# A change to a kernel

A Trainium2 kernel in raw Bass. Each change is traced through the code before it is run; then its result is given, and at the end why.

## The inputs

From the reference program:

~~~python
D_MODEL = 1024
BATCH = 1
SEQ = 512
DEPTH = 2
DEC_BATCH = 8
DEC_SEQ = 1
PAST_LEN = 2048
PAGE_SIZE = 128
N_MIXERS = 2
N_NSA_LAYERS = (DEPTH + 1) // 2
N_GLA_LAYERS = DEPTH // 2
NSA_HEADS = 16
NSA_HEAD_DIM = D_MODEL // NSA_HEADS
NSA_KV_HEADS = 4
NSA_GROUP = NSA_HEADS // NSA_KV_HEADS
NSA_Q_COLS = NSA_HEADS * NSA_HEAD_DIM
NSA_KV_COLS = 2 * NSA_KV_HEADS * NSA_HEAD_DIM
NSA_GATE_OFF = NSA_Q_COLS + 3 * NSA_KV_COLS
NSA_PROJ = NSA_GATE_OFF + 3 * NSA_HEADS
CMP_BLK = 64
SEL_BLK = 64
N_SEL = 16
WINDOW = 512
WIN_Q_BLK = 128
SEL_Q_BLK = 32
ATTN_SCALE = NSA_HEAD_DIM ** -0.5
ROPE_THETA = 10000.0
NEG_INF = -1e30
SEL_FORCE = 1e4
GLA_HEADS = 4
GLA_DK = D_MODEL // 2
GLA_DV = D_MODEL
GLA_DK_HEAD = GLA_DK // GLA_HEADS
GLA_DV_HEAD = GLA_DV // GLA_HEADS
GLA_RANK = 16
GLA_TAU = 16.0
GLA_CHUNK = 32
GLA_SCALE = GLA_DK_HEAD ** -0.5
GLA_PROJ = 2 * GLA_DK + 2 * GLA_DV + GLA_RANK
D_FF = -(-8 * D_MODEL // (3 * 256)) * 256
DN_ALPHA = (2.0 * DEPTH) ** 0.25
~~~

The reference program's inputs, by name, type and shape:

~~~text
x_prompt: float32 [1, 512, 1024]
x_sample: float32 [8, 1, 1024]
cache_cmp_kv: float32 [1, 160, 128, 2, 4, 64]
cache_slc_kv: float32 [1, 160, 128, 2, 4, 64]
cache_win_kv: float32 [1, 8, 512, 2, 4, 64]
state_gla: float32 [1, 8, 4, 128, 256]
page_table: int32 [8, 16]
nsa_w_in: float32 [1, 1024, 2608]
nsa_b_gate: float32 [1, 48]
nsa_pe_cmp: float32 [1, 64, 2, 64]
nsa_w_cmp1: float32 [1, 64, 2, 64, 64]
nsa_w_cmp2: float32 [1, 2, 64, 64]
nsa_w_out: float32 [1, 1024, 1024]
gla_w_in: float32 [1, 1024, 3088]
gla_w_gate2: float32 [1, 16, 512]
gla_b_gate2: float32 [1, 512]
gla_norm_g: float32 [1, 1024]
gla_w_out: float32 [1, 1024, 1024]
ffn_w_gu: float32 [2, 1024, 5632]
ffn_w_down: float32 [2, 2816, 1024]
ln_g: float32 [2, 2, 1024]
ln_b: float32 [2, 2, 1024]
~~~

## The kernel

This version passes the check below. Parts that the changes do not touch are left out, as marked.

~~~python
from collections import namedtuple
from contextlib import ExitStack
import numpy as np
import concourse.bass as bass
from concourse import mybir
ALU = mybir.AluOpType
ACT = mybir.ActivationFunctionType
AX = mybir.AxisListType
F32 = mybir.dt.float32
F32R = mybir.dt.float32r
I32 = mybir.dt.int32
BF16 = mybir.dt.bfloat16
U32 = mybir.dt.uint32
P = 128
D_MODEL = 1024
KT = D_MODEL // P
SEQ = 512
TILES = SEQ // P
NB = 8
NTOK = SEQ + NB
HALF = NTOK // 2
ROWS = [P] * TILES + [NB]
# ... lines 23 to 27 left out
G = 4
R = 4
D = 64
# ... lines 31 to 42 left out
GH = 4
# ... lines 44 to 47 left out
VECS = VEC_Z + 4
# ... lines 49 to 52 left out
        self.eng, self.sem, self.n = eng, sem, 0
# ... lines 54 to 57 left out
class Semaphores:
    def __init__(self, nc):
        self.nc, self.all = nc, []
    def new(self, name):
        self.all.append(self.nc.alloc_semaphore(name))
# ... lines 63 to 69 left out
def phase_project(nc, io, ps, xT, X, S, cst):
    RAWS, SLOTS = RAW, 3
    SPREAD0 = 5
    NT = len(ROWS)
# ... lines 74 to 81 left out
    with ExitStack() as ctx:
        def sb(name, shape, dt=F32):
            return ctx.enter_context(nc.sbuf_tensor(name, shape, dt))
        def sem(name):
            return cst["sems"].new(name)
# ... lines 87 to 99 left out
        x_in = [sem("x_in%d" % t) for t in range(NT)]
# ... lines 101 to 141 left out
        def _(sp):
# ... lines 143 to 145 left out
            for u in range(NU):
# ... lines 147 to 155 left out
                if u == SPREAD0 - 1:
                    sp.wait_ge(pt_in, 16)
                    for hf in range(2):
                        sp.dma_start(S["rows0"][64 * hf:64 * hf + 64, 32], io["nsa_pe_cmp"][0, :, 0, :].unsqueeze(1)
                                     .to_broadcast([BLK, G, D])).then_inc(cst["rows0_in"], 16)
# ... lines 161 to 180 left out
        def _(pool):
            pool.dma_start(rope[:], io["ropeT_tab"]).then_inc(tab_in, 16)
            pool.dma_start(swap[:], io["swap_tab"]).then_inc(tab_in, 16)
            pool.dma_start(pt[:], io["page_table"].rearrange("b p -> (b p)").unsqueeze(0)).then_inc(pt_in, 16)
            pool.dma_start(bg[:], io["nsa_b_gate"][0:1, :].to_broadcast([P, 48])).then_inc(tab_in, 16)
            nc.gpsimd.memset(S["qz"][:], 0.0).then_inc(qz_zero, 1)
            def take_low(u):
                pool.wait_ge(high_done, u + 1)
                nc.gpsimd.tensor_tensor(low[:, u % SLOTS], raw[:, u % RAWS], high[:, u % SLOTS].bitcast(F32),
                                        ALU.subtract).then_inc(low_done, 1)
            def x_low(n):
# ... lines 192 to 194 left out
                nc.gpsimd.tensor_tensor(X[1][part], xT[part], X[0][part].bitcast(F32), ALU.subtract).then_inc(xl_done, 1)
# ... lines 196 to 211 left out
        def _(pe):
# ... lines 213 to 224 left out
            def swap_halves(i):
                pe.wait_ge(raw_done, ROPED[i] + 1)
                if i == 0:
                    pe.wait_ge(tab_in, 48)
                    pe.wait_ge(xT_done, 2 * NT)
# ... lines 230 to 248 left out
            for u in range(NU):
                pe.wait_ge(low_done, u + 1)
                if u == 0:
                    pe.wait_ge(xl_done, 2 * NT)
# ... lines 253 to 276 left out
        def _(act):
            def round_high(u):
# ... lines 279 to 281 left out
                nc.scalar.copy(high[:, u % SLOTS], raw[:, u % RAWS]).then_inc(high_done, 1)
            def naturals(br):
                for t in (1, 3):
                    act.wait_ge(nat_done, br * NT + t + 1)
# ... lines 286 to 290 left out
            for n in range(2 * NT):
# ... lines 292 to 294 left out
                nc.scalar.copy(X[0][part], xT[part]).then_inc(xh_done, 1)
            for u in range(1, SLOTS):
                round_high(u)
            for u in range(NU):
# ... lines 299 to 304 left out
                if b >= 1 and f >= 2:
                    act.wait_ge(nat_done, NT * b)
                nc.scalar.copy(halves(target(u)), ps[:, 2 * (u % 2):2 * (u % 2) + 2, 0:HALF]).then_inc(raw_done, 1)
# ... lines 308 to 317 left out
        def _(dve):
# ... lines 319 to 324 left out
            def naturals(br):
                for t in (0, 2, 4):
                    dve.wait_ge(nat_done, br * NT + t + 1)
                    take_natural(nc.vector.tensor_copy, br, t, nat_dve)
            def rotate(i):
# ... lines 330 to 336 left out
                nc.vector.tensor_tensor(roped(ROPED[i]), by_sin[:, i % 2], by_cos[:, i % 2], ALU.add).then_inc(rope_done, 1)
# ... lines 338 to 344 left out
            nc.vector.tensor_tensor(gpre[:, 0:TILES, :], pg[:, 0:TILES, :], bg[:].unsqueeze(1).to_broadcast([P, TILES, 48]),
                                    ALU.add).then_inc(gate_pre, 1)
            nc.vector.tensor_tensor(gpre[0:NB, TILES, :], pg[0:NB, TILES, :], bg[0:NB, :], ALU.add).then_inc(gate_pre, 1)
# ... lines 348 to 364 left out
def phase_compress(nc, io, ps, S, cst):
    QP = 32
    SHARE = (0, 13, 23, QP)
    PARTS = NB * PAGES // QP
    EXTRA = TILES
    COLS = QP * G
    XC = EXTRA * G
    NALL = NB * PAGES * G + XC
# ... lines 373 to 376 left out
    with ExitStack() as ctx:
        def sb(name, shape, dt=F32):
            return ctx.enter_context(nc.sbuf_tensor(name, shape, dt))
        def sem(name):
            return cst["sems"].new(name)
        rows = (S["rows0"], sb("rows", [P, QP + EXTRA, G, D]))
# ... lines 383 to 387 left out
        MAXC = COLS + XC
        other, pre, sig = (nc.alloc_sbuf_tensor_at("c_" + n, [P, 2, MAXC], F32,
                                                   offset=cst["raw_at"] + 8 * NALL + 8 * MAXC * i)
# ... lines 391 to 421 left out
        def _(pool):
            for n, (c, p) in enumerate(UN):
                if n:
                    load_part(pool, n, 2, rows_sw)
                if n and p == 0:
                    for hf in range(2):
                        pool.dma_start(rows[n % 2][64 * hf:64 * hf + 64, QP], io["nsa_pe_cmp"][0, :, c, :].unsqueeze(1)
                                       .to_broadcast([BLK, G, D])).then_inc(ex_in, 16)
# ... lines 430 to 444 left out
        def _(dve):
            for n, (c, p) in enumerate(UN):
# ... lines 447 to 456 left out
                if p == 0:
                    nc.vector.tensor_copy(other[own, 0, COLS:COLS + 1], bank[far, 0, COLS:COLS + 1]).then_inc(bias_done, 1)
                    dve.wait_ge(bias_done, 2 * c + 1)
                    nc.vector.tensor_tensor(pe_bias[own], bank[own, 0, COLS:COLS + 1], other[own, 0, COLS:COLS + 1],
                                            ALU.add).then_inc(bias_done, 1)
# ... lines 462 to 466 left out
                nc.vector.scalar_tensor_tensor(out=pre[own, :, 0:k], in0=bank[own, :, 0:k], scalar=pe_bias[own],
                                               in1=other[own, :, 0:k], op0=ALU.add, op1=ALU.add).then_inc(pre_done, 1)
# ... lines 469 to 479 left out
        def _(pe):
            for n, (c, p) in enumerate(UN):
# ... lines 482 to 492 left out
                for d in range(D // 2):
                    for far in range(2):
                        for hf in range(2):
                            half = slice(64 * hf, 64 * hf + 64)
# ... lines 497 to 502 left out
            for hf in range(2):
                for c in range(2):
                    half = slice(64 * c, 64 * c + 64)
# ... lines 506 to 510 left out
def phase_cmp_attention(nc, io, ps, S, cst):
# ... lines 512 to 515 left out
    with ExitStack() as ctx:
        def sb(name, shape, dt=F32):
            return ctx.enter_context(nc.sbuf_tensor(name, shape, dt))
        def sem(name):
            return cst["sems"].new(name)
# ... lines 521 to 576 left out
        def _(pe):
# ... lines 578 to 582 left out
            nc.tensor.transpose(ps[0:TILES * G, 7, 0:P], S["ckT"][:, 1, COLS:COLS + TILES * G],
                                cst["ident"][:]).then_inc(vp_done, 1)
# ... lines 585 to 627 left out
        def _(act):
# ... lines 629 to 637 left out
            nc.scalar.copy(vn[:], ps[:, 7, :].rearrange("p (c q) -> p c q", c=4)).then_inc(pT2_ready, 1)
# ... lines 639 to 641 left out
            nc.scalar.copy(pT[:], ps[:, 5, :].rearrange("p (t q) -> p t q", t=TILES)).then_inc(pT_ready, 1)
        @block.vector
        def _(dve):
# ... lines 645 to 674 left out
            nc.vector.tensor_tensor(sp_[:], sp_[:], mx[:].unsqueeze(2).to_broadcast([P, NP4, NPB]),
                                    ALU.subtract).then_inc(e_ready, 1)
# ... lines 677 to 706 left out
def phase_attention(nc, io, ps, X, S, cst, next_units):
# ... lines 708 to 757 left out
    ORDER = []
# ... lines 759 to 771 left out
        kind, n, f = step
# ... lines 773 to 777 left out
    with ExitStack() as ctx:
        def sb(name, shape, dt=F32):
            return ctx.enter_context(nc.sbuf_tensor(name, shape, dt))
        def sem(name):
            return cst["sems"].new(name)
# ... lines 783 to 803 left out
        at = S["qT_at"] + NPG * P * 4
# ... lines 805 to 852 left out
        def _(sp):
            sp.dma_start(pt[:], io["page_table"].rearrange("b p -> (b p)").unsqueeze(0)).then_inc(pt_in, 16)
# ... lines 855 to 882 left out
        def _(pe):
# ... lines 884 to 968 left out
                        ins = nc.tensor.transpose(ps[:, at, u * P:(u + 1) * P], sc[:, q, k:k + P], cst["ident"][:])
# ... lines 970 to 972 left out
                        ins = nc.tensor.transpose(ps[0:NB, at, br * P:(br + 1) * P], pn[:, q, br, :], cst["ident"][:])
# ... lines 974 to 996 left out
            def back(q):
                pe.wait_ge(acc_ready, 2 * (q + 1))
                nc.tensor.transpose(ps[:, fill(("back", q, 0)), 0:P], acc[:, q].rearrange("p u d -> p (u d)"),
                                    cst["ident"][:]).then_inc(fill_done, 1)
# ... lines 1001 to 1045 left out
        def _(act):
# ... lines 1047 to 1056 left out
            def out_high(n):
                p, t, _ = UN[n]
                act.wait_ge(ppv_done, n + 1)
                nc.scalar.copy(X[0][:, p, t * P:(t + 1) * P], ps[:, OUT, 0:P]).then_inc(o_high, 1)
# ... lines 1061 to 1078 left out
        def _(dve):
# ... lines 1080 to 1096 left out
            def out_low(n):
# ... lines 1098 to 1100 left out
                nc.vector.tensor_tensor(X[1][part], ps[:, OUT, 0:P], X[0][part].bitcast(F32), ALU.subtract).then_inc(o_done, 1)
            def keep_scores(i):
# ... lines 1103 to 1105 left out
                if s < SUB_S:
                    m = S["selneg"][:, q, 4 * s:4 * s + 4].unsqueeze(2).to_broadcast([P, 4, BLK])
                    nc.vector.tensor_tensor(sc[:, q, s * KW:(s + 1) * KW].rearrange("h (n l) -> h n l", l=BLK),
                                            src.rearrange("h (n l) -> h n l", l=BLK), m, ALU.add).then_inc(sc_out, 1)
# ... lines 1110 to 1124 left out
            def take_out(q):
# ... lines 1126 to 1130 left out
                for br in range(2):
                    nc.vector.tensor_tensor(og[:, br], ps[:, SAMPLE, br * 256:br * 256 + 256]
                                            .rearrange("h (g d) -> h g d", g=G),
                                            gm[:].unsqueeze(2).to_broadcast([P, G, D]), ALU.mult).then_inc(og_done, 1)
# ... lines 1135 to 1162 left out
            nc.vector.tensor_copy(unit[:], cst["ident"][:]).then_inc(above_ready, 1)
# ... lines 1164 to 1169 left out
            nc.vector.tensor_reduce(gq[:], own_gates[:], AX.X, ALU.add).then_inc(gq_ready, 1)
# ... lines 1171 to 1217 left out
        self.kind = kinds
# ... lines 1219 to 1241 left out
def phase_trunk(nc, io, ps, cst, name, xT, X, H, stages, bounds, store, early=0, cast=0, moved=None, then=None):
# ... lines 1243 to 1248 left out
    with ExitStack() as ctx:
        def sb(n, shape, dt=F32):
            return ctx.enter_context(nc.sbuf_tensor(n + "_" + name, shape, dt))
        def sem(n):
            return cst["sems"].new(n + "_" + name)
# ... lines 1254 to 1321 left out
        def _(pool):
            def take_low(u):
                k = units[u].kc
                pool.wait_ge(high_done, u + 1 - cast)
                nc.gpsimd.tensor_tensor(low(u)[:, 0:k], raw[:, u % RAW, 0:k], high(u)[:, 0:k].bitcast(F32),
                                        ALU.subtract).then_inc(low_done, 1)
            for i in range(-1, NPASS):
                for n in walk.norm_at(i, 5):
# ... lines 1330 to 1332 left out
                    for k in range(KT):
                        pool.wait_ge(xh_done, n * KT + k + 1)
                        nc.gpsimd.tensor_tensor(X[1][:, k, c], xT[:, k, c], X[0][:, k, c].bitcast(F32),
                                                ALU.subtract).then_inc(xl_done, 1)
# ... lines 1337 to 1339 left out
            if then is not None:
                for u in range(AHEAD):
                    pool.wait_ge(cst["pre_high"][then[0]], u + 1)
                    nc.gpsimd.tensor_tensor(cst["w_low"][:, u], raw[:, u], cst["w_high"][:, u].bitcast(F32),
                                            ALU.subtract).then_inc(cst["pre_low"][then[0]], 1)
# ... lines 1345 to 1418 left out
        def _(act):
            def round_high(u):
# ... lines 1421 to 1424 left out
                nc.scalar.copy(high(u)[:, 0:k], raw[:, u % RAW, 0:k]).then_inc(high_done, 1)
# ... lines 1426 to 1431 left out
            def hidden_high(i):
# ... lines 1433 to 1435 left out
                nc.scalar.copy(H[0][:, units[u].m, cols(hf)], h[:, j % 4, 0:width(hf)]).then_inc(hh_done, 1)
            def turned(t):
                n = 2 * t + 1
                act.wait_ge(tr_done, n + 1)
                nc.scalar.copy(store[0:ROWS[t], t, 512:1024], ps[0:ROWS[t], n % 4, :]).then_inc(tr_act, 1)
            for i in range(-1, NPASS):
# ... lines 1442 to 1459 left out
                for n in walk.norm_at(i, 4):
# ... lines 1461 to 1468 left out
                    for k in range(KT):
                        act.wait_ge(normed, n * KT + k + 1)
                        nc.scalar.copy(X[0][:, k, c], xT[:, k, c]).then_inc(xh_done, 1)
            if then is not None:
                for u in range(AHEAD):
                    act.wait_ge(mm_done, walk.end[(last_in(u), 1)] + 1)
                    act.wait_ge(cst["w_in"][then[0]][u], 16)
                    nc.scalar.copy(cst["w_high"][:, u], raw[:, u]).then_inc(cst["pre_high"][then[0]], 1)
# ... lines 1477 to 1480 left out
        def _(dve):
# ... lines 1482 to 1492 left out
            for i, (u, hf) in enumerate(passes):
                t, w, c = units[u], width(hf), cols(hf)
                if t.what == "up":
# ... lines 1496 to 1502 left out
                    nc.vector.tensor_tensor(H[1][:, t.m, c], h[:, j % 4, 0:w], H[0][:, t.m, c].bitcast(F32),
                                            ALU.subtract).then_inc(hl_done, 1)
                elif t.what == "copy":
                    dve.wait_ge(mm_done, i + 1)
                    nc.vector.tensor_copy(t.dst[:, t.m, c], psum(i)).then_inc(out_done, 1)
                elif t.what == "res":
                    dve.wait_ge(mm_done, i + 1)
                    x = xT[:, t.m, c]
                    if t.first:
                        ins = nc.vector.scalar_tensor_tensor(out=x, in0=x, scalar=ALPHA, in1=psum(i), op0=ALU.mult,
                                                             op1=ALU.add)
                    else:
                        ins = nc.vector.tensor_tensor(x, x, psum(i), ALU.add)
                    ins.then_inc(out_done, 1)
                    if t.last and t.m:
# ... lines 1518 to 1520 left out
                        nc.vector.tensor_tensor(total[:, hf, 0:w], xT[:, 0, c] if t.m == 1 else total[:, hf, 0:w], x,
                                                ALU.add).then_inc(sum_done, 1)
                        sums += 1
                for n in walk.norm_at(i, 1):
                    w, c = width(norms[n][1]), cols(norms[n][1])
                    dve.wait_ge(mean_done, n + 1)
                    for q in range(2):
                        x = xT[:, 4 * q:4 * q + 4, c]
                        nc.vector.tensor_tensor(x, x, wide(ps[:, STAT, 0:w], 4), ALU.subtract).then_inc(centred, 1)
                for n in walk.norm_at(i, 2):
                    w = width(norms[n][1])
                    dve.wait_ge(squared, 2 * n + 2)
                    for q, half in enumerate((4, 2, 1)):
                        nc.vector.tensor_tensor(sq[:, 0:half, 0:w], sq[:, 0:half, 0:w], sq[:, half:2 * half, 0:w],
                                                ALU.add).then_inc(folded, 1)
                        if half > 1:
# ... lines 1537 to 1540 left out
                for n in walk.norm_at(i, 4):
# ... lines 1542 to 1544 left out
                    for k in range(KT + 1):
# ... lines 1546 to 1551 left out
                        if k:
                            dve.wait_ge(dve_own, own - (k < KT))
                            x = xT[:, k - 1, c]
                            nc.vector.tensor_scalar(x, x, shift(n)[:, k - 1:k], None, ALU.add).then_inc(normed, 1)
# ... lines 1556 to 1558 left out
def phase_gla(nc, io, ps, xT, X, T, cst, r_units, next_units):
    NT = len(ROWS)
    NCH = SEQ // CH
    CPT = P // CH
    SS, LOW0, LM = 4, 3072, 32
    SLOTS = CPT + 1
    NR = len(r_units)
    KV = [(t, hp) for t in range(TILES) for hp in range(2)]
    PASSES = [(u, hf) for u in range(NR) for hf in range(2)]
    NP = len(PASSES)
    BY_DVE = (1, 2, 3)
    ORDER = [("low", 0), ("pass", 0), ("zs", 0)]
# ... lines 1571 to 1592 stand in the diff
        else:
            ORDER += [("pass", 15), ("silu", 0)]
        if 1 <= t < TILES - 1:
            ORDER.append(("att", t + 1))
        ORDER += [("o", t), ("sq", t)]
        if t == 1:
            ORDER += [("sT", 0), ("sgate", 0)]
    ORDER += [("rec", TILES - 1), ("norm", TILES - 1), ("oT", TILES - 1), ("gate", TILES - 1)]
    def fills(step):
        return {"low": 2, "zs": 1, "z": 1, "vt": 1, "kt": 1, "att": 1, "o": 2, "oT": 2, "sT": 1}.get(step[0], 0)
    FILL, BANK, n, banks, used = {}, [], 0, (6, 7), {}
    for step in ORDER:
# ... lines 1605 to 1607 left out
        for f in range(fills(step)):
            at = banks[n % len(banks)]
            BANK.append((at, used.get(at, 0)))
            used[at] = used.get(at, 0) + 1
            n += 1
    with ExitStack() as ctx:
        def sb(name, shape, dt=F32):
            return ctx.enter_context(nc.sbuf_tensor("g_" + name, shape, dt))
        def sem(name):
            return cst["sems"].new("g_" + name)
        v = sb("v", [P, NT, D_MODEL])
        z = sb("z", [P, GH, NTOK])
        as_ = sb("as", [P, GH, NB])
        lb = sb("lb", [P, GH, SEQ])
        ep_at = nc.sbuf_base
        ep, a = sb("ep", [P, GH, SEQ]), sb("a", [P, GH, NTOK])
        sb("state_tail", [P, 992])
        st = nc.alloc_sbuf_tensor_at("g_state", [P, SLOTS, GH, 256], F32, offset=ep_at)
        lowT = nc.alloc_sbuf_tensor_at("g_lowT", [P, NTOK], F32, offset=ep_at)
        wg = nc.alloc_sbuf_tensor_at("g_w_gate2", [P, 512], F32, offset=ep_at + 2080)
        wl = cst["w_low_rank"]
        ends = sb("ends", [P, GH, NCH])
        ki = lb
        ks = a[:].rearrange("p h n -> p (h n)")[:, 0:GH * SEQ].rearrange("p (h n) -> p h n", h=GH)
# ... lines 1632 to 1640 stand in the diff
        sst = [state3[:, i] for i in range(SS - 1)]
        sst.append(nc.alloc_sbuf_tensor_at("g_s_state3", [P, GH, 256], F32, offset=T["o_at"] + 12288)[:])
        on = nc.alloc_sbuf_tensor_at("g_on", [P, 2, GH, 256], F32, offset=sst_at)
        osn = sb("osn", [P, 256])
        ssq, rs = sb("ssq", [P, NT, GH]), sb("rs", [P, NT, GH])
        raw, w_in = cst["raw"], cst["w_in"]["g"]
        high, low = cst["w_high"], cst["w_low"]
        wl_in, tab = sem("wl_in"), sem("tab")
        s_in, s_out = [sem("s_in%d" % i) for i in range(SS)], [sem("s_out%d" % i) for i in range(SS)]
        p_out = sem("p_out")
        wg_zero, abs_done = sem("wg_zero"), sem("abs")
        high_done, low_done, mm_done, r_act, r_dve = (sem(n) for n in ("high", "low", "mm", "r_act", "r_dve"))
        fill_done, fill_out = sem("fill"), {i: sem("fill_out%d" % i) for i in (0, 1, 6, 7)}
        soft, logsig, lb_ready, ep_done, ends_done, d_ready, as_done, q_ready, en_done, k_ready, ed_done, ks_ready = (
            sem(n) for n in ("soft", "logsig", "lb", "ep_done", "ends", "d", "as_done", "q_scaled", "en", "k_scaled", "ed",
                             "ks_scaled"))
        spread, decayed, s_done, so_done, so_out = (sem(n) for n in ("spread", "decayed", "s_done", "so", "so_out"))
        kv_done, st_done, att_zero = sem("kv"), sem("st"), sem("att_zero")
        pick_ready, vs_done, vs_split, qd_zero, qd_ready = (sem(n) for n in ("pick", "vs_done", "vs_split", "qd_zero", "qd"))
        squared, std, rstd, silu, xh_done, xl_done, s_squared, s_std, s_rstd, sxh_done = (
            sem(n) for n in ("squared", "std", "rstd", "silu", "xh", "xl", "s_squared", "s_std", "s_rstd", "sxh"))
        ach, vch = sem("achain"), sem("vchain")
        block = ctx.enter_context(nc.Block())
        q, k = T["qk"][:, 0:GH, 0:SEQ], T["qk"][:, GH:2 * GH, 0:SEQ]
        vT, o, r = T["o"], T["o"], T["r"]
        qd = nc.alloc_sbuf_tensor_at("g_qd", [P, GH, NB, 32], F32, offset=T["o_at"])
        SPREAD, SO = 2, 5
        def bank(step, f=0):
            return BANK[FILL[step] + f][0]
# ... lines 1670 to 1689 left out
        def cols(t):
            return slice(t * P, t * P + ROWS[t])
# ... lines 1692 to 1694 left out
        def _(sp):
# ... lines 1696 to 1710 left out
            filled(sp, ("vt", 1 + 2 * TILES))
            state_in(SS - 1)
            for b in range(NB):
                sp.wait_ge(s_done, GH * (b + 1))
                sp.dma_start(io["new_gla_s"][0, b].rearrange("h k v -> k h v"), sst[b % SS]).then_inc(s_out[b % SS], 16)
                if b + SS < NB:
                    sp.wait_ge(s_out[b % SS], 16 * (b // SS + 1))
                    sp.wait_ge(so_done, b + 1)
# ... lines 1719 to 1724 left out
            for s in range(SS):
                sp.wait_ge(s_out[s], 16 * len(range(s, NB, SS)))
            sp.wait_ge(p_out, 16)
        @block.gpsimd
        def _(pool):
            def take_low(u):
                pool.wait_ge(high_done, u + 1 - AHEAD)
                nc.gpsimd.tensor_tensor(low[:, u % AHEAD], raw[:, u % RAW], high[:, u % AHEAD].bitcast(F32),
                                        ALU.subtract).then_inc(low_done, 1)
            nc.gpsimd.memset(wg[:], 0.0).then_inc(wg_zero, 1)
# ... lines 1735 to 1741 stand in the diff
                if kind == "qd":
                    filled(pool, ("vt", 1 + 2 * TILES))
                    nc.gpsimd.memset(qd[:], 0.0).then_inc(qd_zero, 1)
                if kind in ("gate", "sgate"):
                    at = cols(n) if kind == "gate" else slice(SEQ, NTOK)
                    pool.wait_ge(*((xh_done, n + 1) if kind == "gate" else (sxh_done, 1)))
                    nc.gpsimd.tensor_tensor(X[1][:, :, at], o[:, :, at], X[0][:, :, at].bitcast(F32),
                                            ALU.subtract).then_inc(xl_done, 1)
                if step == ("gate", 0):
                    for u in range(AHEAD):
                        pool.wait_ge(cst["pre_high"]["t1"], u + 1)
                        nc.gpsimd.tensor_tensor(cst["w_low"][:, u], raw[:, u], cst["w_high"][:, u].bitcast(F32),
                                                ALU.subtract).then_inc(cst["pre_low"]["t1"], 1)
        @block.tensor
        def _(pe):
# ... lines 1757 to 1763 left out
            def project(i):
# ... lines 1765 to 1768 left out
                c = slice(*SPLIT[hf])
# ... lines 1770 to 1775 left out
            def low_rank():
                pe.wait_ge(cst["tabs_in"], 16)
                for f, c in enumerate((slice(0, SEQ), slice(SEQ, NTOK))):
# ... lines 1779 to 1784 left out
            def gate_sample():
# ... lines 1786 to 1788 left out
                for m in range(GH):
                    ins = nc.tensor.matmul(ps[:, at, m * NB:(m + 1) * NB], wg[:, m * P:(m + 1) * P], lowT[:, SEQ:NTOK],
                                           start=True, stop=True)
                ins.then_inc(fill_done, 1)
            def gate_prompt(m):
                at = fill(("z", m))
                taken(pe, ("low", 0), 0)
                nc.tensor.matmul(ps[:, at, :], wg[:, m * P:(m + 1) * P], lowT[:, 0:SEQ], start=True, stop=True)\
                    .then_inc(fill_done, 1)
            def turn_v(f):
                t, c = (NT - 1, f) if f < 2 else ((f - 2) // 2, f % 2)
                at = fill(("vt", f))
                for x in range(4):
                    ins = nc.tensor.transpose(ps[0:ROWS[t], at, x * P:(x + 1) * P], vT[:, 4 * c + x, cols(t)], cst["ident"][:])
                ins.then_inc(fill_done, 1)
# ... lines 1804 to 1816 stand in the diff
                if b == 0:
                    pe.wait_ge(qd_ready, 1)
                for h in range(GH):
                    ins = nc.tensor.matmul(ps[32 * h:32 * h + 32, SO, 0:256], qd[:, h, b, :], sst[b % SS][:, h, :],
                                           start=(b == 0), stop=(b == NB - 1), tile_position=(0, 32 * h))
                ins.then_inc(so_done, 1)
            def turn_keys(t):
                at = fill(("kt", t))
                pe.wait_ge(ks_ready, 1)
                for h in range(GH):
                    ins = nc.tensor.transpose(ps[:, at, h * P:(h + 1) * P], ks[:, h, cols(t)], cst["ident"][:])
                ins.then_inc(fill_done, 1)
            def scores(t):
                at = fill(("att", t))
# ... lines 1831 to 1836 left out
            def update(u):
                t, hp = KV[u]
                taken(pe, ("kt", t))
                if u == 0:
                    pe.wait_ge(so_out, 1)
                    pe.wait_ge(s_done, GH * NB)
                    for f in range(2, 2 + 2 * TILES):
                        taken(pe, ("vt", f))
                for c in range(CPT):
                    if u:
                        pe.wait_ge(st_done, 8 * (u - 1) + 2 * (c + 1))
                    rr = slice(c * CH, (c + 1) * CH)
# ... lines 1849 to 1854 left out
            def output(t):
                taken(pe, ("att", t))
                pe.wait_ge(st_done, 8 * (2 * t + 2))
                for hp in range(2):
                    at = fill(("o", t), hp)
                    for s in range(2):
                        h, dv = 2 * hp + s, slice(s * 256, (s + 1) * 256)
                        ins = nc.tensor.matmul(ps[:, at, dv], att[:, t % 2, h, :], v[:, t, h * 256:(h + 1) * 256],
# ... lines 1863 to 1870 left out
            def turn_out(t):
                for f in range(2):
                    taken(pe, ("o", t), f)
                    at = fill(("oT", t), f)
                    for x in range(4):
                        h, dv = 2 * f + x // 2, (x % 2) * P
                        ins = nc.tensor.transpose(ps[:, at, x * P:(x + 1) * P], on[:, t % 2, h, dv:dv + P], cst["ident"][:])
                    ins.then_inc(fill_done, 1)
            def turn_sample():
                at = fill(("sT", 0))
                pe.wait_ge(so_out, 1)
                for dv in range(2):
                    ins = nc.tensor.transpose(ps[:, at, dv * P:(dv + 1) * P], osn[:, dv * P:(dv + 1) * P], cst["ident"][:])
                ins.then_inc(fill_done, 1)
            for kind, n in ORDER:
                if kind == "pass":
# ... lines 1887 to 1893 left out
                elif kind == "vt":
# ... lines 1895 to 1897 left out
                elif kind == "so":
                    sample_out(n)
                elif kind == "kt":
                    turn_keys(n)
                elif kind == "att":
# ... lines 1903 to 1913 left out
        def take_v(copy, f):
            t, c = (NT - 1, f) if f < 2 else ((f - 2) // 2, f % 2)
            left(copy(v[0:ROWS[t], t, c * 512:(c + 1) * 512], ps[0:ROWS[t], bank(("vt", f)), :]), ("vt", f))
        @block.scalar
        def _(act):
            ch = Chain(act, ach)
            def round_high(u):
                act.wait_ge(mm_done, 2 * (u - AHEAD) + 2)
                act.wait_ge(w_in[u % RAW], arrived(u))
                nc.scalar.copy(high[:, u % AHEAD], raw[:, u % RAW]).then_inc(high_done, 1)
            for step in ORDER:
                kind, n = step
                if kind == "pass":
                    u, hf = PASSES[n]
                    if n not in BY_DVE:
                        act.wait_ge(mm_done, n + 1)
                        nc.scalar.copy(r[:, u, slice(*SPLIT[hf])], ps[:, n % 2, 0:width(n)]).then_inc(r_act, 1)
# ... lines 1931 to 1933 left out
                    taken(act, ("z", n))
                    taken(act, ("zs", 0))
                    nc.scalar.activation(a[:, n], z[:, n], ACT.Abs).then_inc(abs_done, 1)
                elif kind == "soft":
                    act.wait_ge(abs_done, GH)
                    ch.step(nc.scalar.activation(a[:], a[:], ACT.Exp, scale=-1.0))
                    nc.scalar.activation(a[:], a[:], ACT.Ln, bias=cst["one"][:]).then_inc(soft, 1)
# ... lines 1941 to 1949 stand in the diff
                    act.wait_ge(d_ready, 1)
                    act.wait_ge(ep_done, 1)
                    nc.scalar.activation(ki[:], lb[:], ACT.Exp, scale=-1.0 / GLA_TAU).then_inc(en_done, 1)
                    nc.scalar.activation(ks, ks, ACT.Exp, scale=1.0 / GLA_TAU).then_inc(ed_done, 1)
                elif kind == "s":
                    b, c = n // 2, n % 2
                    act.wait_ge(s_in[b % SS], 16 * (b // SS + 1))
# ... lines 1957 to 1960 left out
                elif kind == "kt":
                    filled(act, step)
                    left(nc.scalar.copy(ksn[:, n], ps[:, bank(step), :].rearrange("p (h n) -> p h n", h=GH)), step)
                elif kind == "sfin":
                    act.wait_ge(so_done, NB)
                    nc.scalar.activation(osn[:], ps[:, SO, 0:256], ACT.Square, accum_out=ssq[:, NT - 1, 0:1])\
                        .then_inc(s_squared, 1)
                    act.wait_ge(s_squared, 1)
                    nc.scalar.activation(rs[:, NT - 1, 0:1], ssq[:, NT - 1, 0:1], ACT.Sqrt, bias=cst["eps"][:],
# ... lines 1970 to 1995 left out
                elif kind == "gate":
                    taken(act, ("oT", n), 0)
                    taken(act, ("oT", n), 1)
                    act.wait_ge(mm_done, len(PASSES))
                    nc.scalar.copy(X[0][:, :, cols(n)], o[:, :, cols(n)]).then_inc(xh_done, 1)
                    if n == 0:
                        for u in range(AHEAD):
                            act.wait_ge(cst["w_in"]["t1"][u], 64 if paired(next_units[u]) else 16)
                            nc.scalar.copy(cst["w_high"][:, u], raw[:, u]).then_inc(cst["pre_high"]["t1"], 1)
                elif kind == "sgate":
# ... lines 2006 to 2015 stand in the diff
            def states(u):
                t, hp = KV[u]
                for c in range(CPT):
                    j = t * CPT + c
                    dve.wait_ge(kv_done, CPT * u + c + 1)
                    if t and hp == 0 and c == 0:
                        filled(dve, ("o", t - 1), 1)
                    for s in range(2):
# ... lines 2024 to 2027 left out
                        else:
                            ins = nc.vector.scalar_tensor_tensor(out=st[:, j % SLOTS, h], in0=st[:, (j - 1) % SLOTS, h],
                                                                 scalar=ends[:, h, j:j + 1], in1=kv, op0=ALU.mult,
                                                                 op1=ALU.add)
                        ins.then_inc(st_done, 1)
                    dve.wait_ge(st_done, 8 * u + 2 * (c + 1))
            for step in ORDER:
                kind, n = step
                if kind == "low":
                    for f, c in enumerate((slice(0, SEQ), slice(SEQ, NTOK))):
                        filled(dve, step, f)
                        left(nc.vector.tensor_copy(lowT[:, c], ps[:, bank(step, f), 0:c.stop - c.start]), step, f)
                elif kind == "zs":
                    filled(dve, step)
                    for m in range(GH):
                        ins = nc.vector.tensor_scalar(z[:, m, SEQ:NTOK], ps[:, bank(step), m * NB:(m + 1) * NB],
                                                      cst["vec"][:, VEC_Z + m:VEC_Z + m + 1], None, ALU.add)
                    left(ins, step)
                elif kind == "z":
                    filled(dve, step)
                    left(nc.vector.tensor_scalar(z[:, n, 0:SEQ], ps[:, bank(step), :],
                                                 cst["vec"][:, VEC_Z + n:VEC_Z + n + 1], None, ALU.add), step)
                elif kind == "vt" and not v_by_act(n):
                    filled(dve, step)
                    take_v(nc.vector.tensor_copy, n)
                elif kind == "pass" and n in BY_DVE:
                    u, hf = PASSES[n]
                    dve.wait_ge(mm_done, n + 1)
                    nc.vector.tensor_copy(r[:, u, slice(*SPLIT[hf])], ps[:, n % 2, 0:width(n)]).then_inc(r_dve, 1)
                elif kind == "logsig":
                    dve.wait_ge(soft, 1)
                    nc.vector.scalar_tensor_tensor(out=z[:], in0=z[:], scalar=0.0, in1=a[:], op0=ALU.min,
                                                   op1=ALU.subtract).then_inc(logsig, 1)
                elif kind == "scan":
                    dve.wait_ge(tab, 32)
                    dve.wait_ge(logsig, 1)
                    for h in range(GH):
                        ins = nc.vector.tensor_tensor_scan(lb[:, h, :], reset[:], z[:, h, 0:SEQ], 0.0, ALU.mult, ALU.add)
# ... lines 2066 to 2068 left out
                elif kind == "decay":
# ... lines 2070 to 2072 left out
                    nc.vector.tensor_tensor(d4, l4[:, :, :, CH - 1:CH].to_broadcast([P, GH, NCH, CH]), l4,
                                            ALU.subtract).then_inc(d_ready, 1)
                elif kind == "scale_q":
# ... lines 2076 to 2086 left out
                elif kind == "s":
                    b, c = n // 2, n % 2
                    dve.wait_ge(spread, n + 1)
                    for h in (2 * c, 2 * c + 1):
                        dve.wait_ge(decayed, GH * b + h + 1)
                        nc.vector.scalar_tensor_tensor(out=sst[b % SS][:, h],
                                                       in0=ps[:, SPREAD + n % 3, (h % 2) * 256:(h % 2) * 256 + 256],
                                                       scalar=T["qk"][:, GH + h, SEQ + b:SEQ + b + 1], in1=sst[b % SS][:, h],
# ... lines 2095 to 2106 stand in the diff
                    nc.vector.reciprocal(rs[:, NT - 1, 0:1], rs[:, NT - 1, 0:1]).then_inc(s_rstd, 1)
                    dve.wait_ge(s_rstd, 1)
                    nc.vector.tensor_scalar(osn[:], ps[:, SO, 0:256], rs[:, NT - 1, 0:1], None, ALU.mult).then_inc(so_out, 1)
                elif kind == "sgate":
                    filled(dve, ("sT", 0))
                    dve.wait_ge(silu, 1)
                    for kk in range(KT):
                        c = (kk % 2) * P + 32 * (kk // 2)
                        ins = nc.vector.scalar_tensor_tensor(out=o[:, kk, SEQ:NTOK], in0=ps[:, bank(("sT", 0)), c:c + NB],
                                                             scalar=cst["vec"][:, VEC_N + kk:VEC_N + kk + 1],
                                                             in1=r[:, kk, SEQ:NTOK], op0=ALU.mult, op1=ALU.mult)
                    left(ins, ("sT", 0))
                elif kind == "att":
# ... lines 2120 to 2124 left out
                    left(nc.vector.copy_predicated(att[:, n % 2], mask[:].unsqueeze(1).to_broadcast([P, GH, P]),
                                                   ps[:, bank(step), :].rearrange("p (h n) -> p h n", h=GH)), step)
                elif kind == "kv":
                    if n == 0:
                        dve.wait_ge(ends_done, 1)
                        filled(dve, ("kt", TILES - 1))
# ... lines 2131 to 2145 left out
def shape_tables():
    half = D // 2
    inv = (10000.0 ** (-np.arange(half) / half)).astype(np.float32)
    spot = np.concatenate([np.arange(SEQ), np.full(NB, PAST)]).astype(np.float32)
    turn = (spot[None, :] * np.tile(inv, 4)[:, None]).astype(np.float32)
    first = (np.arange(P) % D < half)[:, None]
    rope = np.stack([np.cos(turn), np.where(first, -np.sin(turn), np.sin(turn))], axis=1).astype(np.float32)
    rope = np.concatenate([rope * np.float32(SCALE), rope], axis=1)
    row = np.arange(P)
    swap = (row[:, None] == np.where(row % D < half, row + half, row - half)[None, :])
    n = np.arange(SEQ // BLK)
# ... lines 2157 to 2161 left out
    expand = gsum.T.reshape(NB * G, NB, HEADS)
    tri = np.broadcast_to(np.arange(NBLK)[None, :] < np.arange(NBLK)[:, None], (NB * G, NBLK, NBLK))
    f = np.float32
    return {"ropeT_tab": np.ascontiguousarray(rope), "swap_tab": swap.astype(f), "ident_tab": np.eye(P, dtype=f), "pm_01_tab": ok.astype(f),
# ... lines 2166 to 2168 left out
            "gla_mask_tab": ((q // CH == q.T // CH) & (q <= q.T)).astype(np.int32),
            "gla_reset_tab": np.broadcast_to(f(1) * (np.arange(SEQ) % CH != 0), (P, SEQ)).astype(f),
# ... lines 2171 to 2176 left out
def feed_forward_stages(io, layer):
    gu, down = (io[n][layer].rearrange("(k p) n -> p k n", p=P) for n in ("ffn_w_gu", "ffn_w_down"))
    stages = []
    for h0, nh in ((0, 8), (8, 7), (15, 7)):
        stages.append((gate_up_units(gu, h0, nh), 8 if h0 == 0 else 0, 0))
        stages.append((down_units(down, h0, nh), 0, KT if h0 + nh == FT else 0))
    return stages
def build(nc, io):
    with ExitStack() as top:
        def sb(name, shape, dt=F32):
            return top.enter_context(nc.sbuf_tensor(name, shape, dt))
        ps = top.enter_context(nc.psum_tensor("ps", [P, 8, 512], F32))
        cst = {"ident": sb("ident", [P, P]), "in": top.enter_context(nc.semaphore("consts_in")), "n": 16,
# ... lines 2190 to 2194 left out
        with nc.Block() as block:
            @block.sync
            def _(sp):
                sp.dma_start(cst["ident"][:], io["ident_tab"]).then_inc(cst["in"], 16)
        S = {}
        cst["mean"] = sb("mean_mat", [P, P])
        cst["eps"] = sb("eps", [P, 1])
        cst["one"] = sb("one", [P, 1])
        cst["vec"] = sb("vec", [P, VECS])
        with nc.Block() as block, nc.sbuf_tensor("vec_rows", [VECS, P], F32) as rows, \
                nc.semaphore("vec_in") as vec_in, nc.semaphore("vec_tr") as vec_tr:
            @block.sync
            def _(sp):
                for at, v in ((0, io["ln_g"].rearrange("l w (k p) -> (l w k) p", p=P)),
# ... lines 2209 to 2211 left out
                    sp.dma_start(rows[at:at + v.shape[0], :], v).then_inc(vec_in, 16)
            @block.tensor
            def _(pe):
                pe.wait_ge(cst["in"], cst["n"])
                pe.wait_ge(vec_in, 16 * 4)
                nc.tensor.transpose(ps[:, 0, 0:VECS], rows[:], cst["ident"][0:VECS, 0:VECS]).then_inc(vec_tr, 1)
# ... lines 2218 to 2266 left out
        T = {"qk": sb("gla_qk", [P, 2 * GH, NTOK]), "r": sb("gla_r", [P, KT, NTOK]), "o": sb("gla_o", [P, KT, NTOK])}
# ... lines 2268 to 2309 left out
~~~

## The check

Each version is built for the chip and then run in the instruction-level simulator with its race detector on. The run must end, and the outputs must be finite and agree with the reference within bounds. A version can fail by a data race, a semaphore race, a deadlock, NaN or inf, wrong values, a read of memory that it has not written, or a refusal by the build. The simulator fills memory that was never written with NaN and refuses most reads of bytes that still belong to an earlier tile.

## Change 1, to the kernel above

~~~diff
--- before.py
+++ after.py
@@ -1571,22 +1571,26 @@
     for m in range(GH):
         ORDER += [("z", m), ("abs", m)]
     ORDER += [("soft", 0), ("pass", 1), ("vt", 0), ("vt", 1), ("pass", 2), ("vt", 2), ("pass", 3), ("vt", 3), ("pass", 4),
-              ("logsig", 0), ("scan", 0), ("pass", 5), ("vt", 4), ("vt", 5), ("pass", 6), ("vt", 6), ("vt", 7), ("pass", 7),
-              ("vt", 8), ("vt", 9), ("decay", 0), ("qd", 0), ("scale_q", 0)]
+              ("logsig", 0), ("scan", 0), ("as", 0), ("vs", 0), ("pass", 5), ("vt", 4), ("vt", 5), ("pass", 6), ("vt", 6),
+              ("vt", 7), ("decay", 0), ("pass", 7), ("vt", 8), ("vt", 9)]
     for b in range(NB):
+        if b == NB - 1:
+            ORDER += [("kt", t) for t in range(TILES)]
         ORDER += [("s", 2 * b), ("s", 2 * b + 1)]
+        if b == 0:
+            ORDER += [("qd", 0), ("scale_q", 0)]
         ORDER += [[("scale_k", 0)], [("scale_end", 0)], []][min(b, 2)]
         if b in (0, 1, 3, 4, 6):
             ORDER.append(("pass", 8 + (0, 1, 3, 4, 6).index(b)))
         if b:
             ORDER.append(("so", b - 1))
-    ORDER += [("kt", 0), ("kt", 1), ("so", NB - 1), ("kt", 2), ("kt", 3), ("sfin", 0), ("att", 0), ("att", 1)]
+    ORDER += [("pass", 13), ("so", NB - 1), ("sfin", 0), ("att", 0), ("att", 1)]
     for t in range(TILES):
         ORDER.append(("kv", 2 * t))
         if t:
             ORDER += [("rec", t - 1), ("norm", t - 1)]
         else:
-            ORDER += [("pass", 13), ("pass", 14)]
+            ORDER.append(("pass", 14))
         ORDER.append(("kv", 2 * t + 1))
         if t:
             ORDER += [("oT", t - 1), ("gate", t - 1)]
@@ -1632,9 +1636,9 @@
         ksn = z[:].rearrange("p h n -> p (h n)")[:, 0:GH * SEQ].rearrange("p (t h n) -> p t h n", t=TILES, h=GH)
         att_at = nc.sbuf_base
         att = sb("att", [P, 2, GH, P])
-        vs_high = nc.alloc_sbuf_tensor_at("g_vs_high", [NB, D_MODEL], F32R, offset=att_at)
-        vs_low = nc.alloc_sbuf_tensor_at("g_vs_low", [NB, D_MODEL], F32R, offset=T["o_at"] + 4096)
-        pick = nc.alloc_sbuf_tensor_at("g_pick", [NB, NB, P], F32R, offset=T["o_at"] + 8192)
+        HI, LO = slice(0, NB), slice(32, 32 + NB)
+        vs = nc.alloc_sbuf_tensor_at("g_vs", [32 + NB, D_MODEL], F32R, offset=att_at)
+        pick = nc.alloc_sbuf_tensor_at("g_pick", [32 + NB, NB, P], F32R, offset=ep_at + 4 * 2 * GH * SEQ)
         mask, reset = sb("mask", [P, P], I32), sb("reset", [P, SEQ])
         sst_at = nc.sbuf_base
         state3 = sb("s_state", [P, SS - 1, GH, 256])
@@ -1735,7 +1739,7 @@
             for step in ORDER:
                 kind, n = step
                 if kind == "sfin":
-                    pool.wait_ge(so_done, NB)
+                    pool.wait_ge(spread, 2 * NB)
                     nc.gpsimd.memset(att[:], 0.0).then_inc(att_zero, 1)
                 if kind == "pass" and n % 2 == 1 and n // 2 + AHEAD < NR:
                     take_low(n // 2 + AHEAD)
@@ -1804,13 +1808,13 @@
             def spread_v(w):
                 b, c = w // 2, w % 2
                 if w == 0:
-                    pe.wait_ge(pick_ready, 1)
+                    pe.wait_ge(pick_ready, 2)
                     pe.wait_ge(vs_split, 1)
                 if w >= 3:
                     pe.wait_ge(s_done, 2 * (w - 2))
                 half = slice(c * 512, (c + 1) * 512)
-                nc.tensor.matmul(ps[:, SPREAD + w % 3, :], pick[:, b, :], vs_high[:, half], start=True, stop=False)
-                nc.tensor.matmul(ps[:, SPREAD + w % 3, :], pick[:, b, :], vs_low[:, half], start=False, stop=True)\
+                nc.tensor.matmul(ps[:, SPREAD + w % 3, :], pick[HI, b, :], vs[HI, half], start=True, stop=False)
+                nc.tensor.matmul(ps[:, SPREAD + w % 3, :], pick[LO, b, :], vs[LO, half], start=False, stop=True)\
                     .then_inc(spread, 1)
             def sample_out(b):
                 pe.wait_ge(s_done, GH * (b + 1))
@@ -1941,9 +1945,10 @@
                 elif kind == "vt" and v_by_act(n):
                     filled(act, step)
                     take_v(nc.scalar.copy, n)
-                elif kind == "decay":
+                elif kind == "as":
                     act.wait_ge(logsig, 1)
                     nc.scalar.activation(as_[:], z[:, :, SEQ:NTOK], ACT.Exp, scale=1.0 / GLA_TAU).then_inc(as_done, 1)
+                elif kind == "decay":
                     act.wait_ge(lb_ready, 1)
                     nc.scalar.activation(ep[:], lb[:], ACT.Exp, scale=1.0 / GLA_TAU).then_inc(ep_done, 1)
                 elif kind == "scale_q":
@@ -2006,10 +2011,10 @@
                     taken(act, ("sT", 0))
                     act.wait_ge(mm_done, len(PASSES))
                     nc.scalar.copy(X[0][:, :, SEQ:NTOK], o[:, :, SEQ:NTOK]).then_inc(sxh_done, 1)
-                elif kind == "qd":
+                elif kind == "vs":
                     for c in range(2):
                         taken(act, ("vt", c))
-                    nc.scalar.copy(vs_high[:], v[0:NB, NT - 1, :]).then_inc(vs_done, 1)
+                    nc.scalar.copy(vs[HI], v[0:NB, NT - 1, :]).then_inc(vs_done, 1)
         @block.vector
         def _(dve):
             ch = Chain(dve, vch)
@@ -2095,12 +2100,14 @@
                                                        op0=ALU.mult, op1=ALU.add).then_inc(s_done, 1)
                 elif kind == "qd":
                     dve.wait_ge(qd_zero, 1)
-                    nc.vector.tensor_copy(pick[:], cst["ident"][0:NB, 0:NB].unsqueeze(2).to_broadcast([NB, NB, P]))\
-                        .then_inc(pick_ready, 1)
                     diag = qd[:].rearrange("p h b x -> p h (b x)")[:, :, 0:NB * 33 - 32:33]
                     nc.vector.tensor_scalar(diag, T["qk"][:, 0:GH, SEQ:NTOK], GSCALE, None, ALU.mult).then_inc(qd_ready, 1)
+                elif kind == "vs":
+                    for rows in (HI, LO):
+                        nc.vector.tensor_copy(pick[rows], cst["ident"][rows, rows].unsqueeze(2).to_broadcast([NB, NB, P]))\
+                            .then_inc(pick_ready, 1)
                     dve.wait_ge(vs_done, 1)
-                    nc.vector.tensor_tensor(vs_low[:], v[0:NB, NT - 1, :], vs_high[:].bitcast(F32), ALU.subtract)\
+                    nc.vector.tensor_tensor(vs[LO], v[0:NB, NT - 1, :], vs[HI].bitcast(F32), ALU.subtract)\
                         .then_inc(vs_split, 1)
                 elif kind == "sfin":
                     dve.wait_ge(s_std, 1)
~~~

### Trace

1. Hunks in order.
 - ORDER: adds ("as",0) and ("vs",0) after scan. Moves decay before pass 7, qd/scale_q after s 1, the four kt before s 14, and pass 13 before ("so",7).
 - Buffers: `vs` [40,1024] F32R at att_at replaces vs_high/vs_low. `pick` becomes [40,8,128] at ep_at + 16384.
 - Pool sfin: wait so_done 8 becomes spread 16.
 - spread_v: waits pick_ready 2; matmuls use rows 0-7, then 32-39; banks 2-4.
 - ACT: "decay" is split into "as" and "decay"; "qd" becomes "vs".
 - DVE: the pick copies (two) and the low part move to "vs"; qd keeps diag.

2. Bytes of `pick`. ep is 4·512·4 = 8192 B, a is 4·520·4 = 8320 B and state_tail is 3968 B, together 20480 B. `pick` is 8·128·4 = 4096 B from 16384, so it ends exactly at 20480. It covers the last 128 B of a: flat floats 2048 to 2079, head 3, columns 488 to 519. Who still needs them? `ks` is `[:, 0:GH * SEQ]`, floats 0 to 2047, ending where `pick` begins. The last full reader of a is logsig, `in1=a[:]`. DVE scan issues `dve.wait_ge(logsig, 1)` before its own work, and vs follows scan in ORDER, so logsig has completed before `pick` is written. ACT's writes of a precede `soft`, which DVE also awaited. No conflict in these bytes.

3. `pick` against `st`. st has 5 slots of 4096 B; slot 4 is exactly `pick`, and j = 4 is its first write. Could spread matmuls still be reading? DVE has executed `dve.wait_ge(spread, n + 1)` through n = 15, hence spread 16, before any kv step. The increment sits on the second matmul of each pair, and the Trainium skill's TensorE page says matmuls complete in program order, so the first is covered too.

4. `vs` against att. vs needs 1024·4 = 4096 B per partition; att is 2·4·128·4 = 4096 B. Rows 0-7 are written by ACT after `taken(act, ("vt", c))` for c = 0, 1, which covers all 1024 columns of `v[0:NB, NT - 1, :]`. Rows 32-39 are written by DVE after vs_done. Rows 8-31 are unwritten, but HI and LO never name them. Pool zeroes att after spread 16, which follows both writers through vs_split and all readers. Did the old wait on so_done guard anything else here? so reads qd and sst, neither in att. DVE sfin still descends from ACT's `so_done, NB` through s_std. The weaker wait suffices.

5. Values. `ident[32:40, 32:40]` is an 8×8 identity, so `pick[LO, b, :]` selects row 32+b of vs, the low part of v row b. HI selects row b. The sum is v[b] on all 128 output partitions. The subtraction's two SBUF inputs, v and vs[HI], both start at partition 0; only the output starts at 32. No input-quadrant hazard exists.

6. Semaphores. pick_ready reaches 2 by two DVE copies and PE waits for 2 at w = 0; vs_split reaches 1. as_ is still produced by ACT after logsig and before s 0. decay keeps its lb_ready wait. ep overwrites lowT/wg only after the logsig chain, which needs all z fills taken.

7. Deadlock, first trips. DVE vs waits vs_done; ACT vs needs only logsig and vt 0, 1, all earlier. PE s 0 then follows. DVE runs s 0, s 1, then qd. Pool's qd memset needs vt 9 filled, which PE issues before s 0. PE so 0 comes at b = 1, after DVE's qd, so qd_ready arrives. Scale_q on ACT waits d_ready and ep_done, both from the earlier decay.

8. Middle and last trips. For b = 6, ACT needs s_in[2] at 32; SP loads it once so_done is 3, from PE so 2 issued at b = 3. For b = 7, so_done 4 comes from so 3 at b = 4. At b = 7 PE does kt 0..3: ks_ready comes from scale_end at b = 1, and kt 2 needs kt 0's bank taken by ACT, which reaches kt 0 after s 13. PE has already issued spread 13 and so 5. Then s 14 needs s_done 24 and s 15 needs 26, from s steps already spread. so 6 needs 28, so 7 needs 32. No cycle appears.

9. Fill banks and passes. vs, as and s have no fills, so the sequence vt 0..9, kt 0..3, att alternates over 6, 7 unchanged. Passes remain 0..15 ascending: 8 to 12 at b = 0, 1, 3, 4, 6, then 13, 14, 15. kt writes ksn over z; the scan's reads precede ks_ready. The printed lines do not show whether ACT waits on as_done before s (lines 1957-1960), but that code is untouched.

10. Does the moved qd region still suit? Pool waits vt 9 before zeroing the first 4096 B of o. sst[3] loads behind the same fill. vs_low and the old pick no longer occupy o at all.

11. Are the new PE operands legal? Both operands of the second matmul start at partition 32, an allowed row-tile start, K = 8 fits a 32-row tile, and the output starts at 0. No tile_position is written; how the builder derives it is not shown.

12. Row tiles in one bank. HI uses row tile 0 and LO row tile 32, back to back into the same bank 2 + w % 3 with no wait. The Trainium skill's PSUM page says different row tiles must not access one PSUM bank at the same time, and that such writes raise a collision or give wrong sums on silicon. On the chip this is a real exposure. Under the check, both writes belong to one engine's queue, and the simulated sum is start then accumulate in order. Whether the race detector separates row tiles of one engine is not shown. This suspicion stays open.

13. Weighing. Addresses, waits, order and values close. The riskiest access is the LO matmul into the HI matmul's bank. If flagged, it would be a data race by bank conflict; a refusal over the implied row position is less likely. The riskiest new allocation, `pick` over a's tail, is closed by `dve.wait_ge(logsig, 1)`. The forecast is a pass, with the row-tile conflict as the main doubt.

Verdict before the run: it passes the check (chance of passing: 69 in 100).

### Result

The version failed with a data race.

~~~text
PsumBankConflict: PSUM bank conflict (core 0): PE WRITE(ps) and the earlier PE WRITE(ps) both use PSUM bank 2, partitions 0-31, and nothing orders them: the earlier instruction is PE instruction #8631 and engine PE is only synchronized with PE instructions through #8598. PSUM collision: two Tensor Engine matmuls from different row tiles (stationary operands at SBUF partitions 0 and 32, tiling mode 32x128) write the same PSUM bank quadrant (partitions 0-127 and 0-127) without ordering. The PE array runs different row tiles of one tiling mode concurrently; on trn2 this is NRT error 1004 (PSUM_COLLISION) at 4 or more fp32 columns per matmul and silently wrong sums at 1-2 columns.
Prior Instruction I-22326 :  PE Matmult wait:S[g_vs_split]>=1 out=[dt.float32@ps_set+1024:[[4096, 128], [1, 512]]] in=[dt.float32r@g_vs_21929_set:[[1024, 8], [1, 512]], dt.float32r@g_pick_21930_set:[[1024, 8], [1, 128]]] start_tensor_calc=True stop_tensor_calc=False tile_size=(32, 128) tile_position=(0, 0) 
Current Instruction I-22327 :  PE Matmult out=[dt.float32@ps_set+1024:[[4096, 128], [1, 512]]] in=[dt.float32r@g_vs_21929_set+32768:[[1024, 8], [1, 512]], dt.float32r@g_pick_21930_set+32768:[[1024, 8], [1, 128]]] start_tensor_calc=False stop_tensor_calc=True tile_size=(32, 128) tile_position=(32, 0)  update:S[g_spread]++1
~~~

## Trying a fix

Step 12 found it: the first pair in `spread_v`, I-22326 (row tile 0, `HI`) and I-22327 (row tile 32, `LO`), writes bank 2 unordered. Every pair needs its `LO` matmul to await completion of `HI`; `vs_split`, at 1 already, can count those completions.

~~~diff
--- before.py
+++ after.py
@@ -1814,5 +1814,7 @@
                     pe.wait_ge(s_done, 2 * (w - 2))
                 half = slice(c * 512, (c + 1) * 512)
-                nc.tensor.matmul(ps[:, SPREAD + w % 3, :], pick[HI, b, :], vs[HI, half], start=True, stop=False)
+                nc.tensor.matmul(ps[:, SPREAD + w % 3, :], pick[HI, b, :], vs[HI, half], start=True, stop=False)\
+                    .then_inc(vs_split, 1)
+                pe.wait_ge(vs_split, w + 2)
                 nc.tensor.matmul(ps[:, SPREAD + w % 3, :], pick[LO, b, :], vs[LO, half], start=False, stop=True)\
                     .then_inc(spread, 1)
~~~

DVE brings `vs_split` to 1 and each `HI` matmul adds one, so `w + 2` holds only after the current `HI` has completed. Later increments follow the wait on PE, so none races. Reuse of bank `SPREAD + w % 3` three steps later is already ordered through `spread` and `s_done`. No bytes or semaphores are added. A left-out use of `vs_split`, or a later fault hidden by this first collision, remains the risk; a pass is likely. Chance of passing: 84 in 100.

The patched version passed the check.

The run confirms that waiting on `HI`'s completion before `LO` closes the collision, and that `vs_split` can carry the count; the patched version was not run on a chip. It cures the fault with the order the pair needs. It ends the overlap of the two matmuls, which was the fault, and keeps the whole change. The printed lines show no other pair of row tiles sharing a bank.

## Why change 1 failed

The deciding rule is on the Trainium skill's PSUM page: matmuls from different row tiles must not write one bank at the same time, and software has to order them. The skill's TensorE page takes the row tile from the operands' start partition. Before the change `vs_high`, `vs_low` and `pick` all started at partition 0, so both matmuls of a pair used one row tile and queue order was enough.

The fault is real on a chip: the PSUM page reports the collision error at 4 or more columns, and each half here has 512. This kernel on a chip: not run.

The trace in hindsight. Step 12 found the exact pair and named the rule, then weakened it: "Under the check, both writes belong to one engine's queue, and the simulated sum is start then accumulate in order." That queue order might protect the bank was an assumption. The PSUM page it cited makes different row tiles the exception, and the check lists races in its scope. Step 11 also left the row position open with "No tile_position is written", although the TensorE page derives it from the operands' start partitions.

Step 13 kept the conflict as the main doubt, but its "Addresses, waits, order and values close" is false for waits and order: no wait orders the pair at any w, so it should have forecast a failure. Steps 2 and 8 hold on the byte total and on the counts of `s_done`.

To carry over. When a change gives two matmuls operands in different row tiles of one tiling mode, check whether both write the same PSUM bank and quadrant: queue order does not keep them apart, whether or not they form an accumulation pair. The later one must be ordered after the earlier one's completion, be given another bank or quadrant, or use the same row tile as the earlier one.
